# A change to a kernel

A Trainium2 kernel in Tile for eight cores. Each change is traced through the code before it is run; then its result is given, and at the end why.

## The inputs

From the reference program:

~~~python
D_MODEL = 1024
BATCH = 1
SEQ = 2048
DEPTH = 1
HEAD_DIM = 64
ATTN_WIDTH = 3 * D_MODEL // 4
N_ATTN_HEADS = ATTN_WIDTH // HEAD_DIM
CONV_WIDTH = D_MODEL - ATTN_WIDTH
MIX_WIDTH = ATTN_WIDTH + CONV_WIDTH
IN_WIDTH = 4 * ATTN_WIDTH + 4 * CONV_WIDTH
CONV_K = 3
DILATED_PATTERNS = ((128, 1), (512, 4), (2048, 16))
BLOCK = 128
ROPE_THETA = 10000.0
NORM_EPS = 1e-6
kernel_name = "hybrid_dilated_attn_shortconv_layer"
_drawn_inputs = setup_float32
def setup_float32(seed: int = 0) -> dict:
    key = jax.random.key(0)
    ks = jax.random.split(key, 6)
    x = jax.random.normal(ks[0], (BATCH, SEQ, D_MODEL), jnp.float32)
    norm_pre_g = 1.0 + 0.01 * jax.random.normal(ks[1], (D_MODEL,), jnp.float32)
    w_in = jax.random.normal(ks[2], (D_MODEL, IN_WIDTH), jnp.float32) * D_MODEL ** -0.5
    conv_w = jax.random.normal(ks[3], (CONV_K, CONV_WIDTH), jnp.float32) * CONV_K ** -0.5
    w_out = jax.random.normal(ks[4], (MIX_WIDTH, D_MODEL), jnp.float32) * MIX_WIDTH ** -0.5
    norm_post_g = 1.0 + 0.01 * jax.random.normal(ks[5], (D_MODEL,), jnp.float32)
    return {"x": x, "norm_pre_g": norm_pre_g, "w_in": w_in, "conv_w": conv_w,
            "w_out": w_out, "norm_post_g": norm_post_g}
def setup_float32(seed=0):
    import zlib
    import numpy as np
    out = dict(_drawn_inputs(seed))
    spreads = {}
    factors = {'norm_pre_g': 3.561, 'norm_post_g': 7.66}
    for name, (base, spread) in spreads.items():
        noise = np.random.default_rng([zlib.crc32(name.encode()), seed]).standard_normal(out[name].shape)
        drawn = base * np.exp(spread * noise) if base else spread * noise
        out[name] = __import__('jax').numpy.asarray(drawn.astype(out[name].dtype))
    for name, factor in factors.items():
        out[name] = (out[name] * factor).astype(out[name].dtype)
    return out
def setup_inputs():
    return {k: jnp.asarray(v).astype(jnp.bfloat16) for k, v in setup_float32(0).items()}
~~~

## The kernel

This version passes the check below. Parts that the changes do not touch are left out, as marked.

~~~python
import numpy as np
import ml_dtypes
from concourse import mybir
import concourse.bass as bass
BF = mybir.dt.bfloat16
F32 = mybir.dt.float32
ACTF = mybir.ActivationFunctionType
ALU = mybir.AluOpType
NPBF = ml_dtypes.bfloat16
SHIFT = 24.0
LO, HI = float(NPBF(np.exp(-70.0))), float(NPBF(np.exp(70.0)))
def input_shard_spec():
    return {}
def _consts():
    pos = np.arange(2048, dtype=np.float64)
    inv = 10000.0 ** (-np.arange(32, dtype=np.float64) * 2.0 / 64)
    ang = inv[:, None] * pos[None, :]
    cos = np.tile(np.cos(ang), (4, 1))
    s = np.sin(ang)
    sin = np.concatenate([-s, s, -s, s], 0)
    cs = np.stack([cos, sin], 1).astype(NPBF)
    perm = np.zeros((128, 128))
# ... lines 23 to 27 left out
    def masks(q1, q4):
        on = (q4[None] - k) % 4 == 0
        return [k <= q1[None], (k <= q4[None]) * (1 + on), k >= q1[None], (k >= q4[None]) * 1 + on, on]
# ... lines 31 to 47 left out
    hm[0, 0:2] = 0.0
    return cs, sq, maskb, sel.astype(NPBF), pair, hm
def _exact_consts():
    ang = np.arange(2048, dtype=np.float64)[:, None] * (10000.0 ** (-np.arange(32, dtype=np.float64) * 2.0 / 64))[None]
    c, s = np.cos(ang), np.sin(ang)
    rp = np.concatenate([c, c, -s, s], 1).astype(np.float32)
    qi = np.arange(128)[:, None]
    kj = np.arange(256)[None]
    ok = (qi + 128 - kj >= 0) & (qi + 128 - kj <= 128)
    mk = np.stack([ok, ok & (kj >= 128)], 0)
    return rp, np.where(mk, 0.0, -1e30).astype(np.float32), np.eye(128).astype(NPBF)
def exact_path(tc, ins, out):
# ... lines 60 to 62 left out
    qkv = nc.dram_tensor("e_qkv", [2048, 2304], BF)
    gz = nc.dram_tensor("e_gz", [2048, 1280], F32)
    uz = nc.dram_tensor("e_uz", [2050, 256], F32)
    num = nc.dram_tensor("e_num", [3, 2048, 768], F32)
    md = nc.dram_tensor("e_md", [3, 2048, 24], F32)
    with tc.sbuf_pool(name="ec", bufs=1) as ec:
        idn = ec.tile([128, 128], BF, name="e_idn")
        nc.sync.dma_start(out=idn[:], in_=id_d[:, :])
        g8 = ec.tile([128, 1024], BF, name="e_g")
        nc.sync.dma_start(out=g8[:], in_=ins["norm_pre_g"].rearrange("(o d) -> o d", o=1).broadcast_to([128, 1024]))
        gp = ec.tile([128, 1024], BF, name="e_gp")
        nc.sync.dma_start(out=gp[:], in_=ins["norm_post_g"].rearrange("(o d) -> o d", o=1).broadcast_to([128, 1024]))
        cw = ec.tile([128, 3, 256], BF, name="e_cw")
        for j in range(3):
            nc.sync.dma_start(out=cw[:, j, :], in_=ins["conv_w"][j:j + 1, :].broadcast_to([128, 256]))
        mh = ec.tile([128, 1], F32, name="e_mh")
        nc.vector.memset(mh[:], -0.5)
        zr = ec.tile([2, 256], F32, name="e_zr")
        nc.vector.memset(zr[:], 0.0)
        nc.sync.dma_start(out=uz[0:2, :], in_=zr[:])
        def rms(wkp, xt):
            sq = wkp.tile([128, 1024], F32, name="e_sq")
            ss = wkp.tile([128, 1], F32, name="e_ss")
            nc.scalar.activation(sq[:], xt, ACTF.Square, accum_out=ss[:])
            nc.vector.tensor_scalar(ss[:], ss[:], 1.0 / 1024, 1e-6, op0=ALU.mult, op1=ALU.add)
            nc.gpsimd.tensor_tensor(ss[:], ss[:], mh[:], op=ALU.pow)
            return ss
        def silu(wkp, z, n, name):
            th = wkp.tile([128, n], F32, name=name)
            nc.scalar.activation(th[:], z, ACTF.Tanh, scale=0.5)
            nc.vector.tensor_scalar(th[:], th[:], 0.5, 0.5, op0=ALU.mult, op1=ALU.add)
            nc.vector.tensor_tensor(th[:], th[:], z, op=ALU.mult)
            return th
        with tc.sbuf_pool(name="e1", bufs=1) as e1, tc.psum_pool(name="ep1", bufs=2) as ep:
            wi = e1.tile([128, 8, 4096], BF, name="e_wi")
            nc.sync.dma_start(out=wi[:], in_=ins["w_in"].rearrange("(k p) e -> p k e", p=128))
            with tc.For_i(0, 16, 1) as i:
                r0 = i * 128
                xt = e1.tile([128, 1024], BF, name="e_x")
                nc.sync.dma_start(out=xt[:], in_=x[bass.ds(r0, 128), :])
                rp = e1.tile([128, 4, 32], F32, name="e_rp")
                nc.sync.dma_start(out=rp[:], in_=rp_d[bass.ds(r0, 128), :].rearrange("p (a f) -> p a f", a=4))
                rs = rms(e1, xt[:])
                h = e1.tile([128, 1024], BF, name="e_h")
                nc.vector.scalar_tensor_tensor(h[:], xt[:], rs[:], g8[:], op0=ALU.mult, op1=ALU.mult)
                hT = e1.tile([128, 8, 128], BF, name="e_hT")
                for k in range(8):
                    tp = ep.tile([128, 128], BF, name="e_tp")
                    nc.tensor.transpose(tp[:], h[:, 128 * k:128 * k + 128], idn[:])
                    nc.vector.tensor_copy(hT[:, k, :], tp[:])
                z = e1.tile([128, 4096], F32, name="e_z")
                for e in range(8):
                    ps = ep.tile([128, 512], F32, name="e_ps")
# ... lines 116 to 118 left out
                ro = e1.tile([128, 2304], BF, name="e_ro")
                zv = z[:, 0:1536].rearrange("p (h a f) -> p h a f", a=2, f=32)
                t1 = e1.tile([128, 24, 2, 32], F32, name="e_t1")
                t2 = e1.tile([128, 24, 2, 32], F32, name="e_t2")
# ... lines 123 to 128 left out
                go = e1.tile([128, 1280], F32, name="e_go")
# ... lines 130 to 133 left out
                u = e1.tile([128, 256], F32, name="e_u")
                nc.vector.tensor_tensor(u[:], z[:, 3072:3328], z[:, 3584:3840], op=ALU.mult)
                nc.sync.dma_start(out=uz[bass.ds(r0 + 2, 128), :], in_=u[:])
        for pi, d in enumerate((1, 4, 16)):
            with tc.sbuf_pool(name=f"e2_{d}", bufs=1) as e2, tc.psum_pool(name=f"ep2_{d}", bufs=2) as ep:
                nb = 16 // d
                with tc.For_i(0, 16, 1) as u:
# ... lines 141 to 143 left out
                    def rows(t, s, c0, c1):
                        return t[bass.ds(s, 128, d), c0:c1]
                    mk = e2.tile([128, 256], F32, name="e_mk")
# ... lines 147 to 149 left out
                    qc = e2.tile([128, 2304], BF, name="e_qc")
                    nc.sync.dma_start(out=qc[:], in_=rows(qkv, cur, 0, 2304))
                    kp = e2.tile([128, 1536], BF, name="e_kp")
                    nc.sync.dma_start(out=kp[:], in_=rows(qkv, prv, 768, 2304))
                    nm = e2.tile([128, 768], F32, name="e_nm")
                    mo = e2.tile([128, 24], F32, name="e_mo")
                    for h2 in range(6):
                        tp = ep.tile([128, 3, 128], BF, name="e_tq")
                        for j, src in enumerate((qc[:, 128 * h2:128 * h2 + 128], kp[:, 128 * h2:128 * h2 + 128], qc[:, 768 + 128 * h2:896 + 128 * h2])):
                            nc.tensor.transpose(tp[:, j, :], src, idn[:])
                        qk = e2.tile([128, 3, 128], BF, name="e_qk")
                        nc.vector.tensor_copy(qk[:], tp[:])
                        for hh in range(2):
                            hd = 2 * h2 + hh
                            pr = slice(64 * hh, 64 * hh + 64)
                            sp_ = ep.tile([128, 256], F32, name="e_sp")
                            nc.tensor.matmul(sp_[:], qk[pr, 0, :], qk[pr, 1:3, :].rearrange("p a k -> p (a k)"), start=True, stop=True)
                            s = e2.tile([128, 256], F32, name="e_s")
                            nc.vector.scalar_tensor_tensor(s[:], sp_[:], 0.125, mk[:], op0=ALU.mult, op1=ALU.add)
                            nc.vector.reduce_max(mo[:, hd:hd + 1], s[:], axis=mybir.AxisListType.X)
                            ng = e2.tile([128, 1], F32, name="e_ng")
                            nc.vector.tensor_scalar(ng[:], mo[:, hd:hd + 1], -1.0, None, op0=ALU.mult)
                            p = e2.tile([128, 256], BF, name="e_p")
                            nc.scalar.activation(p[:], s[:], ACTF.Exp, bias=ng[:], accum_out=mo[:, 12 + hd:13 + hd])
                            pt = ep.tile([128, 2, 128], BF, name="e_pt")
                            for j in range(2):
                                nc.tensor.transpose(pt[:, j, :], p[:, 128 * j:128 * j + 128], idn[:])
                            pT = e2.tile([128, 2, 128], BF, name="e_pT")
                            nc.vector.tensor_copy(pT[:], pt[:])
                            op_ = ep.tile([128, 64], F32, name="e_op")
# ... lines 180 to 184 left out
        with tc.sbuf_pool(name="e3", bufs=1) as e3, tc.psum_pool(name="ep3", bufs=2) as ep:
            wo = e3.tile([128, 8, 1024], BF, name="e_wo")
            nc.sync.dma_start(out=wo[:], in_=ins["w_out"].rearrange("(k p) d -> p k d", p=128))
            with tc.For_i(0, 16, 1) as i:
                r0 = i * 128
                nm = e3.tile([128, 3, 768], F32, name="e_nm3")
                mo = e3.tile([128, 3, 24], F32, name="e_mo3")
# ... lines 192 to 194 left out
                go = e3.tile([128, 1280], F32, name="e_go3")
                nc.sync.dma_start(out=go[:], in_=gz[bass.ds(r0, 128), :])
                us = e3.tile([128, 3, 256], F32, name="e_us")
                for j in range(3):
                    nc.sync.dma_start(out=us[:, j, :], in_=uz[bass.ds(r0 + j, 128), :])
                xt = e3.tile([128, 1024], BF, name="e_x3")
                nc.sync.dma_start(out=xt[:], in_=x[bass.ds(r0, 128), :])
                mx = e3.tile([128, 12], F32, name="e_mx")
                nc.vector.tensor_tensor(mx[:], mo[:, 0, 0:12], mo[:, 1, 0:12], op=ALU.max)
                nc.vector.tensor_tensor(mx[:], mx[:], mo[:, 2, 0:12], op=ALU.max)
                w = e3.tile([128, 3, 12], F32, name="e_w")
                D = e3.tile([128, 12], F32, name="e_D")
                t = e3.tile([128, 12], F32, name="e_t")
# ... lines 208 to 216 left out
                o = e3.tile([128, 12, 64], F32, name="e_o")
# ... lines 218 to 225 left out
                mix = e3.tile([128, 1024], BF, name="e_mix")
# ... lines 227 to 232 left out
                mT = e3.tile([128, 8, 128], BF, name="e_mT")
                for k in range(8):
                    tp = ep.tile([128, 128], BF, name="e_tp3")
                    nc.tensor.transpose(tp[:], mix[:, 128 * k:128 * k + 128], idn[:])
                    nc.vector.tensor_copy(mT[:, k, :], tp[:])
                y = e3.tile([128, 1024], F32, name="e_y")
                for hf in range(2):
                    ps = ep.tile([128, 512], F32, name="e_ps3")
# ... lines 241 to 245 left out
                ot = e3.tile([128, 1024], BF, name="e_ot")
                nc.vector.tensor_tensor(ot[:], y[:], xt[:], op=ALU.add)
                nc.sync.dma_start(out=out[bass.ds(r0, 128), :], in_=ot[:])
def kernel(tc, ins, outs):
    nc = tc.nc
    out = outs[0][0]
    with tc.sbuf_pool(name="fl", bufs=1) as fl:
        bsum = fl.tile([1, 1], F32, name="bsum")
        bint = fl.tile([1, 1], mybir.dt.int32, name="bint")
        main_path(tc, ins, out, bsum, bint)
        bad = nc.values_load(bint[:], min_val=0, max_val=1)
        with tc.If(bad != 0):
            exact_path(tc, ins, out)
def main_path(tc, ins, out, bsum, bint):
# ... lines 260 to 265 left out
    pid = nc.sync.partition_id()
    pidg = nc.gpsimd.partition_id()
    pidv = nc.vector.partition_id()
    parv = (pidv % 2) * 32
# ... lines 270 to 277 left out
    ):
        xo = sb.tile([128, 2, 1024], BF, name="xo")
# ... lines 280 to 283 left out
        xh = sb.tile([8, 1024], BF, name="xh")
        hm = sb.tile([8, 1], F32, name="hm")
        cs = sb.tile([128, 2, 2048], BF, name="cs")
        sq = sb.tile([128, 2, 128], BF, name="sq")
# ... lines 288 to 290 left out
        g8 = sb.tile([14, 128], BF, name="g8")
        nc.sync.dma_start(out=g8[0:8, :], in_=ins["norm_pre_g"].rearrange("(k p) -> k p", k=8))
        nc.sync.dma_start(out=g8[8:14, :], in_=conv_w.rearrange("j (a p) -> (j a) p", p=128))
        wgc = sb.tile([128, 8, 1792], BF, name="wgc")
# ... lines 295 to 297 left out
        wqkv = sb.tile([128, 3, 8, 128], BF, name="wqkv")
        offa = nc.s_assert_within(pid * 128 - ((pid + 2) // 8) * 192, 0, 704, skip_runtime_bounds_check_because="pid is in range(8)")
        offb = (pid // 2) * 128 + 64
        def load_qkv(m):
            for o_ in (offa, offb):
                c_ = 0 if o_ is offa else 64
                nc.sync.dma_start(out=wqkv[:, m, :, c_:c_ + 64],
                                  in_=w_in[:, bass.ds(o_ + 768 * m, 64)].rearrange("(k p) e -> p k e", p=128))
        load_qkv(1)
# ... lines 307 to 309 left out
        wu = sb.tile([128, 512], BF, name="wu")
        nc.vector.memset(wu[:], 0.0)
        mh = sb.tile([128, 1], F32, name="mh")
        nc.vector.memset(mh[:], -0.5)
        nsh = sb.tile([128, 1], F32, name="nsh")
        nc.vector.memset(nsh[:], -SHIFT)
        one8 = sb.tile([8, 1], F32, name="one8")
        nc.vector.memset(one8[:], 1.0)
        V1 = sb.tile([128, 16, 192], BF, name="V1")
        V4 = sb.tile([128, 16, 192], BF, name="V4")
        nc.gpsimd.memset(V1[:, :, 64:128], 1.0)
        ho = sb.tile([128, 2, 1024], BF, name="ho")
        tl = sb.tile([1, 1], F32, name="tl")
        nc.scalar.activation(tl[:], mh[0:1, :], ACTF.Exp)
        for i in range(10):
            wps = pst.tile([128, 1024], F32, name="s")[:, 0:512]
            nc.tensor.matmul(wps[:], wu[:, 0:128], wu[:], start=True, stop=True)
        ssq = [sb.tile([128, 1], F32, name=f"ss{a}") for a in range(2)]
        rr = [sb.tile([128, 1], F32, name=f"rr{a}") for a in range(2)]
        for a in range(2):
            nc.scalar.activation(ho[:, a, :], xo[:, a, :], ACTF.Square, accum_out=ssq[a][:])
            nc.vector.tensor_scalar(rr[a][:], ssq[a][:], 1.0 / 1024, 1e-6, op0=ALU.mult, op1=ALU.add)
            nc.gpsimd.tensor_tensor(rr[a][:], rr[a][:], mh[:], op=ALU.pow)
            nc.vector.tensor_scalar(ho[:, a, :], xo[:, a, :], rr[a][:], None, op0=ALU.mult)
        gps = pst.tile([128, 14], BF, name="s")
        nc.tensor.transpose(gps[:], g8[:], ident[0:14, 0:14])
        gT = sb.tile([128, 8], F32, name="gT")
        nc.vector.tensor_copy(gT[:], gps[:, 0:8])
        cwT = sb.tile([128, 6], F32, name="cwT")
        nc.vector.tensor_scalar(cwT[:], gps[:, 8:14], 0.5, None, op0=ALU.mult)
        hT = sb.tile([128, 8, 4, 66], BF, name="hT")
        for a in range(2):
            for k4 in range(2):
                tp = pst.tile([128, 4, 128], BF, name="s") if a else pm.tile([128, 4, 128], BF, name="mm")
# ... lines 344 to 354 left out
        ev = [sb.tile([128, 8, 512], BF, name=f"ev{t}") for t in range(4)]
        rc = [None] + [sb.tile([128, 8, 64], BF, name=f"rc{t}") for t in range(1, 4)]
        rq = [sb.tile([128, 8, 32], BF, name=f"rq{u}") for u in range(2)]
        dn = [None] + [sb.tile([8, 96], BF, name=f"dn{t}") for t in range(1, 4)]
        dq = [sb.tile([8, 64 - 32 * u], BF, name=f"dq{u}") for u in range(2)]
        bad8 = sb.tile([1, 8, 5], BF, name="bad8")
        badc = sb.tile([8, 5], F32, name="badc")
        with tc.collective(replica_groups=[list(range(8))],
                           shared_outs=[e[:] for e in ev + rc[1:] + dn[1:] + rq + dq + [bad8]], sems=15) as cc:
            gate_p = sb.tile([1, 4], BF, name="gate_p")
            gate_t = sb.tile([1, 32], BF, name="gate_t")
            mb = sb.tile([128, 960], BF, name="mb")
            sel = sb.tile([8, 14, 128], BF, name="sel")
            pair = sb.tile([128, 2, 128], F32, name="pair")
            wo = sb.tile([128, 8, 1024], BF, name="wo")
            gp = sb.tile([128, 512], BF, name="gp")
            xr = sb.tile([128, 3, 512], BF, name="xr")
            gq = sb.tile([128, 256], BF, name="gq")
            xq = sb.tile([128, 2, 256], BF, name="xq")
            mq = sb.tile([128, 2, 192], BF, name="mq")
            def gather(t):
                n = cc.remote_dma_broadcast_einops(ev[t][:], hT[:, :, t, 2:66], remote_sem=cc.sems[t],
                                                   repeat="R p k f -> S p k (R f)")
                cc.wait_inc(cc.sems[t], n, acquire=[ev[t][:]])
            def load_rope(eng, h):
                eng.dma_start(out=cs[:, :, 512 * h:512 * h + 512], in_=cs_d[:, :, 512 * h:512 * h + 512])
            def load_w(eng, a, b):
                eng.dma_start(out=wgc[:, :, a:b], in_=wgc_src[:, :, a:b])
            def load_wo(a):
                nc.sync.dma_start(out=wo[:, a:a + 4, :], in_=w_out.rearrange("(k p) d -> p k d", p=128)[:, a:a + 4, :])
            def load_out():
                nc.sync.dma_start(out=pair[:], in_=pair_d[:, :, :])
                for h in range(2):
                    nc.sync.dma_start(out=gp[64 * h:64 * h + 64, :], in_=ins["norm_post_g"][512 * h:512 * h + 512].rearrange("(o d) -> o d", o=1).broadcast_to([64, 512]))
                    nc.sync.dma_start(out=xr[64 * h:64 * h + 64, :, :],
                                      in_=x[512:2048, :].rearrange("(t n) d -> n t d", t=3)[bass.ds(pid * 64, 64), :, 512 * h:512 * h + 512])
            def load_last():
                nc.sync.dma_start(out=mq[:], in_=mb_d.rearrange("u p f -> p u f")[:, :, 0:192])
                for h in range(4):
                    nc.sync.dma_start(out=gq[32 * h:32 * h + 32, :], in_=ins["norm_post_g"][256 * h:256 * h + 256].rearrange("(o d) -> o d", o=1).broadcast_to([32, 256]))
                    nc.sync.dma_start(out=xq[32 * h:32 * h + 32, :, :],
                                      in_=x[bass.ds(pid * 64, 64), 256 * h:256 * h + 256].rearrange("(u i) d -> i u d", u=2))
            ssh = sb.tile([8, 1], F32, name="ssh")
            hh = sb.tile([8, 1024], BF, name="hh")
            rh = sb.tile([8, 1], F32, name="rh")
            def halo():
                nc.scalar.activation(hh[:], xh[:], ACTF.Square, accum_out=ssh[:])
                nc.vector.tensor_scalar(rh[:], ssh[:], 1.0 / 1024, 1e-6, op0=ALU.mult, op1=ALU.add)
                nc.gpsimd.tensor_tensor(rh[:], rh[:], mh[0:8, :], op=ALU.pow)
                nc.vector.tensor_scalar(hh[:], xh[:], rh[:], hm[:], op0=ALU.mult, op1=ALU.mult)
            def halo_t():
                tph = pst.tile([128, 8, 8], BF, name="s")
                for k in range(8):
                    nc.tensor.transpose(tph[:, k, :], hh[:, 128 * k:128 * k + 128], ident[0:8, 0:8])
                nc.vector.tensor_tensor(hT[:, :, :, 0:2], tph[:].rearrange("p k (t i) -> p k t i", t=4),
                                        gT[:].unsqueeze(2).unsqueeze(3).to_broadcast([128, 8, 4, 2]), op=ALU.mult)
            sg = sb.tile([128, 6, 256], BF, name="sg")
            hTo = hT[:, :, :, 2:66]
            def silu2(dst, ps):
                th = w1.tile([128, 256], F32, name="th")
                nc.scalar.activation(th[:], ps, ACTF.Tanh, scale=0.5)
                nc.vector.scalar_tensor_tensor(dst, th[:], 1.0, ps, op0=ALU.add, op1=ALU.mult)
            def gate(i):
                ps = pst.tile([128, 1024], F32, name="s")[:, 0:512]
                for k in range(8):
                    nc.tensor.matmul(ps[:, 0:256], wgc[:, k, 128 * i:128 * i + 128], hTo[:, k], start=(k == 0), stop=(k == 7))
                silu2(sg[:, i, :], ps[:, 0:256])
            cv = sb.tile([128, 2, 256], BF, name="cv")
            def conv(a):
                def proj(c, halo):
                    ps = pm.tile([128, 512], F32, name="mm")
                    n = 264 if halo else 256
                    for k in range(8):
                        nc.tensor.matmul(ps[:, 0:n], wgc[:, k, 768 + 256 * c + 128 * a:768 + 256 * c + 128 * a + 128],
                                         hT[:, k] if halo else hTo[:, k], start=(k == 0), stop=(k == 7))
                    return ps[:, 0:n]
                ch = proj(0, True)
                chs = w1.tile([128, 264], F32, name="chs")
# ... lines 433 to 435 left out
                u = w1.tile([128, 4, 66], F32, name="u")
                nc.vector.tensor_tensor(u[:].rearrange("p t i -> p (t i)"), chs[:], c_c, op=ALU.mult)
                y = w1.tile([128, 4, 64], F32, name="y")
# ... lines 439 to 443 left out
                y2 = w1.tile([128, 256], F32, name="y2")
# ... lines 445 to 447 left out
                sgc = w1.tile([128, 256], F32, name="sgc")
# ... lines 449 to 451 left out
            K = sb.tile([128, 2048], BF, name="K")
            Qs = [sb.tile([128, 512], BF, name=f"Q{t}") for t in range(4)]
            def proj_pieces(t):
                def pr(m):
                    ps = pm.tile([128, 512], F32, name="mm")
                    for k in range(8):
                        nc.tensor.matmul(ps[:], wqkv[:, m, k, :], ev[t][:, k, :], start=(k == 0), stop=(k == 7))
                    z = wk.tile([128, 512], BF, name="z")
                    nc.scalar.activation(z[:], ps[:], ACTF.Copy)
                    t1 = wk.tile([128, 512], BF, name="t1")
                    nc.vector.tensor_tensor(t1[:], z[:], cs[:, 0, 512 * t:512 * t + 512], op=ALU.mult)
                    return z, t1
                def rot(z, t1):
                    pr_ = pst.tile([128, 1024], F32, name="s")[:, 0:512] if t < 3 else pm.tile([128, 512], F32, name="mm")
                    nc.tensor.matmul(pr_[:], perm, z[:], start=True, stop=True)
                    t2 = wk.tile([128, 512], BF, name="t2")
                    nc.vector.tensor_tensor(t2[:], pr_[:], cs[:, 1, 512 * t:512 * t + 512], op=ALU.mult)
                    return t1, t2
                zk = pr(1)
                yield
                pv = pst.tile([128, 1024], F32, name="s")[:, 0:512] if t < 3 else pm.tile([128, 512], F32, name="mm")
                def vv(j):
                    for k in range(8):
                        nc.tensor.matmul(pv[:, 128 * j:128 * j + 128], ev[t][:, k, 128 * j:128 * j + 128], wqkv[:, 2, k, :],
                                         start=(k == 0), stop=(k == 7))
                vv(0)
# ... lines 478 to 493 left out
                Q = Qs[t]
# ... lines 495 to 507 left out
            def pads(s_, n):
                for _ in range(n):
                    nc.tensor.matmul(s_[:, 0:512], wu[:, 0:128], wu[:], start=True, stop=True)
            def attn_pieces(t):
                Q = Qs[t]
                oA = po.tile([128, 512], F32, name="oA")
                oB = po.tile([128, 256], F32, name="oB")
                first = [True, True]
                QA, QB, KA, KB = Q[0:64, :], Q[64:128, :], K[0:64, :], K[64:128, :]
                def scores(blocks, nA, m, aoff, moff):
                    n, nB = len(blocks), nA // 2
                    s_ = pst.tile([128, 1024], F32, name="s")
# ... lines 520 to 523 left out
                    p = pp.tile([128, 768], BF, name="p")
# ... lines 525 to 530 left out
                def pvs(p, blocks, nA, m):
                    nB = nA // 2
                    for i, (ks, vt, qa, qb) in enumerate(blocks):
                        nc.tensor.matmul(oA[:, qa], vt[0:m, 0:128], p[0:m, nA * i:nA * i + nA], start=first[0], stop=False, skip_group_check=True)
                        first[0] = False
                    for i, (ks, vt, qa, qb) in enumerate(blocks):
                        nc.tensor.matmul(oB[:, qb], vt[0:m, 64:192], p[0:m, 512 + nB * i:512 + nB * (i + 1)], start=first[1], stop=False, skip_group_check=True)
                        first[1] = False
                S_ = slice
                c0 = 4 * t
                def d1(bs, d):
                    return [(S_(128 * (b - d), 128 * (b - d) + 128), V1[:, b - d, :], S_(128 * (b - c0), 128 * (b - c0) + 128), S_(64 * (b - c0), 64 * (b - c0) + 64)) for b in bs]
                def d4(tk):
                    return [(S_(512 * tk + r, 512 * tk + 512, 4), V4[:, 4 * tk + r, :], S_(r, 512, 4), S_(r, 256, 4)) for r in range(4)]
# ... lines 545 to 557 left out
                tA = wk.tile([128, 512], BF, name="tA")
                tB = wk.tile([128, 256], BF, name="tB")
# ... lines 560 to 568 left out
            def out_pieces(t):
                cl = wk.tile([8, 96], BF, name="cl")
                nc.vector.tensor_scalar(cl[:], dn[t][:], LO, HI, op0=ALU.max, op1=ALU.min)
                rdb = wk.tile([8, 96], BF, name="rdb")
                with nc.allow_low_precision("bf16 reciprocal of a bf16 sum"):
                    nc.vector.reciprocal(rdb[:], cl[:])
                nc.vector.tensor_copy(rc[t][64:128, 4:6, :], rc[t][0:64, 6:8, :])
                m1 = wk.tile([128, 6, 64], BF, name="m1")
                nc.vector.tensor_tensor(m1[:], rc[t][:, 0:6, :], sg[:, :, 64 * t:64 * t + 64], op=ALU.mult)
                yield
                rb = pm.tile([128, 6, 64], F32, name="mm")
                for i in range(6):
                    nc.tensor.matmul(rb[:, i, :], sel[:, i, :], rdb[:, 0:64], start=True, stop=(i >= 4), skip_group_check=True)
                    if i < 4:
                        for p in range(2):
                            nc.tensor.matmul(rb[:, i, 32 * p:32 * p + 32], sel[:, 6 + 2 * i + p, :], rdb[:, 64:96], start=False, stop=(p == 1), skip_group_check=True)
                mx = wk.tile([128, 6, 64], BF, name="mx")
                nc.vector.tensor_tensor(mx[:], m1[:], rb[:], op=ALU.mult)
                yield
                yp = pm.tile([128, 512], F32, name="mm")
                for i in (6, 7, 0, 1, 2, 3, 4, 5):
                    lhs = mx[:, i, :] if i < 6 else cv[:, i - 6, 64 * t:64 * t + 64]
                    for h in range(2):
                        nc.tensor.matmul(yp[64 * h:64 * h + 64, :], lhs, wo[:, i, 512 * h:512 * h + 512], start=(i == 6), stop=(i == 5), skip_group_check=True)
                ne = wk.tile([8, 96], BF, name="ne")
                nc.vector.scalar_tensor_tensor(ne[:], cl[:], 1.0, dn[t][:], op0=ALU.mult, op1=ALU.not_equal, accum_out=badc[:, t - 1:t])
                jk = w1.tile([128, 512], BF, name="jk")
                sy = wk.tile([128, 1], F32, name="sy")
                nc.scalar.activation(jk[:], yp[:], ACTF.Square, accum_out=sy[:])
                yield
                f0 = wk.tile([128, 512], BF, name="f0")
                nc.vector.tensor_tensor(f0[:], yp[:], gp[:], op=ALU.mult)
                p1 = pm.tile([128, 1], F32, name="mm")
                nc.tensor.matmul(p1[:], pair[:, 0, :], sy[:], start=True, stop=True)
                ry = wk.tile([128, 1], F32, name="ry")
                nc.vector.tensor_scalar(ry[:], p1[:], 1.0 / 1024, 1e-6, op0=ALU.mult, op1=ALU.add)
                nc.gpsimd.tensor_tensor(ry[:], ry[:], mh[:], op=ALU.pow)
                yield
                fo = wk.tile([128, 512], BF, name="fo")
                nc.vector.scalar_tensor_tensor(fo[:], f0[:], ry[:], xr[:, t - 1, :], op0=ALU.mult, op1=ALU.add)
                n = cc.remote_dma_broadcast_einops(ev[t][:], fo[:], remote_sem=cc.sems[8 + t], repeat="R p f -> S p R f")
                cc.wait_inc(cc.sems[8 + t], n, acquire=[ev[t][:]])
                yield
            def store(t):
                for h in range(2):
                    nc.sync.dma_start(out=out[512 * t:512 * t + 512, 512 * h:512 * h + 512].rearrange("(r i) d -> i r d", i=64),
                                      in_=ev[t][64 * h:64 * h + 64])
            def attn_last():
                Q = Qs[0]
                KA, KB, QB = K[0:64, :], K[64:128, :], Q[64:128, :]
                acc = {}
                def scores(u, blocks, m, moff):
                    n, nq = len(blocks), 64
                    res = []
                    sides = [(KA, Q[0:64, 256 * u:256 * u + 256], mq[0:m, u, moff:moff + nq])]
                    if u == 0:
                        sides.append((KB, QB, mb[0:m, moff:moff + nq]))
                    k = len(sides)
                    s_ = pst.tile([128, 1024], F32, name="s")
                    pads(s_, npad[0])
                    for i, (ks, vt, qb) in enumerate(blocks):
                        for j, (k_, q_, _) in enumerate(sides):
                            nc.tensor.matmul(s_[0:m, 512 * j + nq * i:512 * j + nq * i + nq], k_[:, ks], q_[:, qb], start=True, stop=True)
                    p = pp.tile([128, 768], BF, name="p")
                    pv = p[0:m, 0:512].rearrange("p (s q) -> p s q", s=2)[:, 0:k, 0:n * nq]
                    nc.scalar.activation(pv, s_[0:m, :].rearrange("p (s q) -> p s q", s=2)[:, 0:k, 0:n * nq], ACTF.Exp, scale=0.125, bias=nsh[0:m, :])
                    for j, (_, _, mk) in enumerate(sides):
                        a = p[0:m, 256 * j:256 * j + n * nq].rearrange("p (b q) -> p b q", b=n)
                        nc.vector.tensor_tensor(a, a, mk.unsqueeze(1).to_broadcast([m, n, nq]), op=ALU.mult)
                        res.append(p[:, 256 * j:256 * j + 256])
                    return res
                def pvs(ps, u, blocks, m):
                    nq = 64
                    for side, p in enumerate(ps):
                        key = (u, side)
                        if key not in acc:
                            acc[key] = [po.tile([128, 512 if side == 0 else 256], F32, name="oA" if side == 0 else "oB"), True]
                        o = acc[key]
                        for i, (ks, vt, qb) in enumerate(blocks):
                            nc.tensor.matmul(o[0][:, qb], vt[0:m, 64 * side:64 * side + 128], p[0:m, nq * i:nq * i + nq],
                                             start=o[1], stop=False, skip_group_check=True)
                            o[1] = False
                def send(u):
                    tA = wk.tile([128, 512], BF, name="tA")
                    nc.vector.tensor_copy(tA[0:65, 0:256], acc[(u, 0)][0][0:65, 0:256])
                    s_ = cc.sems[4 if u == 0 else 13]
                    n = cc.remote_dma_broadcast_einops(rq[u][0:64], tA[0:64, 0:256], remote_sem=s_, rearrange="R p (S f) -> S p R f")
                    n += cc.remote_dma_broadcast_einops(dq[u][:, 0:32], tA[64:65, 0:256], remote_sem=s_, rearrange="R p (S f) -> S (R p) f")
                    if u == 0:
                        tB = wk.tile([128, 256], BF, name="tB")
                        nc.scalar.activation(tB[:], acc[(0, 1)][0][:], ACTF.Copy)
                        n += cc.remote_dma_broadcast_einops(rq[0][64:128], tB[64:128, :], remote_sem=s_, rearrange="R p (S f) -> S p R f")
                        n += cc.remote_dma_broadcast_einops(dq[0][:, 32:64], tB[0:1, :], remote_sem=s_, rearrange="R p (S f) -> S (R p) f")
                        cc.wait_inc(s_, n, acquire=[rq[0][:], dq[0][:]])
                    else:
                        cc.wait_inc(s_, n, acquire=[rq[1][0:64], dq[1][:]])
                S_ = slice
                def d1(bs, d):
                    return [(S_(128 * (b - d), 128 * (b - d) + 128), V1[:, b - d, :], S_(64 * b, 64 * b + 64)) for b in bs]
                def d4(tk):
                    return [(S_(512 * tk + r, 512 * tk + 512, 4), V4[:, 4 * tk + r, :], S_(r, 256, 4)) for r in range(4)]
                kinds = [(d1(range(4), 0), 128, 0), (d1(range(1, 4), 1), 128, 128), (d4(0), 128, 64)]
                jobs = [(u,) + k for u in range(2) for k in kinds]
                ps = {}
                for i in range(len(jobs) + 2):
                    if i < len(jobs):
                        ps[i] = scores(*jobs[i])
                    if i >= 2:
                        pvs(ps.pop(i - 2), *jobs[i - 2][:3])
                    if i == len(kinds) + 1:
                        send(0)
                    if i == len(jobs) + 1:
                        send(1)
                    if i >= 1:
                        yield
            def out_last(u):
                w = 64 - 32 * u
                cl = wk.tile([8, 96], BF, name="cl")
                nc.vector.tensor_scalar(cl[:, 0:w], dq[u][:], LO, HI, op0=ALU.max, op1=ALU.min)
                if u == 0:
                    rdl.append(sb.tile([8, 96], BF, name="rdl"))
                rd = rdl[0]
                with nc.allow_low_precision("bf16 reciprocal of a bf16 sum"):
                    nc.vector.reciprocal(rd[:, 64 * u:64 * u + w], cl[:, 0:w])
                nc.vector.tensor_copy(m1x[u][64:128, :, :], rq[u][0:64, 6:8, :])
                m1 = wk.tile([128, 6, 64], BF, name="m1")
                c_ = slice(32 * u, 32 * u + 32)
                nc.vector.tensor_tensor(m1[0:64, :, 0:32], rq[u][0:64, 0:6, :], sg[0:64, :, c_], op=ALU.mult)
                nc.vector.tensor_tensor(m1[64:128, 0:4, 0:32], rq[0][64:128, u::2, :], sg[64:128, 0:4, c_], op=ALU.mult)
                nc.vector.tensor_tensor(m1[64:128, 4:6, 0:32], m1x[u][64:128, :, :], sg[64:128, 4:6, c_], op=ALU.mult)
                yield
                rb = pm.tile([128, 6, 32], F32, name="mm")
                for i in range(6):
                    nc.tensor.matmul(rb[:, i, :], sel[:, i, :], rd[:, 64 * u:64 * u + 32], start=True, stop=(i >= 4), skip_group_check=True)
                    if i < 4:
                        nc.tensor.matmul(rb[:, i, :], sel[:, 6 + 2 * i + u, :], rd[:, 32:64], start=False, stop=True, skip_group_check=True)
                mx = wk.tile([128, 6, 64], BF, name="mx")
                nc.vector.tensor_tensor(mx[:, :, 0:32], m1[:, :, 0:32], rb[:], op=ALU.mult)
                yield
                yp = pm.tile([128, 256], F32, name="mm")
                for i in (6, 7, 0, 1, 2, 3, 4, 5):
                    lhs = mx[:, i, 0:32] if i < 6 else cv[:, i - 6, c_]
                    for h in range(4):
                        nc.tensor.matmul(yp[32 * h:32 * h + 32, :], lhs, wo[:, i, 256 * h:256 * h + 256], start=(i == 6), stop=(i == 5), skip_group_check=True,
                                         tile_position=(0, 32 * h))
                ne = wk.tile([8, 96], BF, name="ne")
                nc.vector.scalar_tensor_tensor(ne[:, 0:w], cl[:, 0:w], 1.0, dq[u][:], op0=ALU.mult, op1=ALU.not_equal, accum_out=badc[:, 3 + u:4 + u])
                if u:
                    bp = pm.tile([1, 5], F32, name="mm")
                    nc.tensor.matmul(bp[:], one8[:], badc[:], start=True, stop=True)
                jk = w1.tile([128, 512], BF, name="jk")
                sy = wk.tile([128, 1], F32, name="sy")
                nc.scalar.activation(jk[:, 0:256], yp[:], ACTF.Square, accum_out=sy[:])
                f0 = wk.tile([128, 512], BF, name="f0")
                nc.vector.tensor_tensor(f0[:, 0:256], yp[:], gq[:], op=ALU.mult)
                yield
                p1 = pm.tile([128, 1], F32, name="mm")
                nc.tensor.matmul(p1[:], pair[:, 1, :], sy[:], start=True, stop=True)
                ry = wk.tile([128, 1], F32, name="ry")
                nc.vector.tensor_scalar(ry[:], p1[:], 1.0 / 1024, 1e-6, op0=ALU.mult, op1=ALU.add)
                nc.gpsimd.tensor_tensor(ry[:], ry[:], mh[:], op=ALU.pow)
                fo = wk.tile([128, 512], BF, name="fo")
                nc.vector.scalar_tensor_tensor(fo[:, 0:256], f0[:, 0:256], ry[:], xq[:, u, :], op0=ALU.mult, op1=ALU.add)
                n = cc.remote_dma_broadcast_einops(last(u), fo[:, 0:256], remote_sem=cc.sems[8 if u == 0 else 14], repeat="R p f -> S p R f")
                cc.wait_inc(cc.sems[8 if u == 0 else 14], n, acquire=[last(u)])
                if u:
                    bs = sb.tile([1, 5], BF, name="bs")
                    nc.vector.tensor_copy(bs[:], bp[:])
                    n = cc.remote_dma_broadcast_einops(bad8[:], bs[:], remote_sem=cc.sems[12], repeat="R p f -> S p R f")
                    cc.wait_inc(cc.sems[12], n, acquire=[bad8[:]])
                    nc.vector.tensor_reduce(bsum[:], bad8[:].rearrange("p r f -> p (r f)"), axis=mybir.AxisListType.X, op=ALU.add)
                    nc.vector.tensor_scalar(bint[:], bsum[:], 0.0, None, op0=ALU.is_gt)
                yield
            rdl = []
            m1x = [sb.tile([128, 2, 32], BF, name=f"m1x{u}") for u in range(2)]
            def last(u):
                return ev[0][:].rearrange("p r f -> p (r f)")[:, 2048 * u:2048 * u + 2048].rearrange("p (r f) -> p r f", r=8)
            def store_last(u):
                for h in range(4):
                    nc.sync.dma_start(out=out[0:512, 256 * h:256 * h + 256].rearrange("(r v i) d -> i v r d", v=2, i=32)[:, u],
                                      in_=last(u)[32 * h:32 * h + 32])
            with tc.manual_schedule(engines={mybir.EngineType.PE, mybir.EngineType.Pool, mybir.EngineType.SP, mybir.EngineType.DVE, mybir.EngineType.Activation}):
                A = [attn_last()] + [attn_pieces(t) for t in range(1, 4)]
                P = [proj_pieces(t) for t in range(4)]
                O = [out_pieces(t) for t in range(1, 4)]
                H = [out_last(0), out_last(1)]
                C = [conv(a) for a in range(2)]
                env = {f"{n}{i + b}": g for n, b, gs in (("A", 0, A), ("P", 0, P), ("O", 1, O), ("H", 0, H), ("C", 0, C)) for i, g in enumerate(gs)}
                def warm(n):
                    for i in range(n):
                        wps = pst.tile([128, 1024], F32, name="s")[:, 0:512]
                        nc.tensor.matmul(wps[:], wu[:, 0:128], wu[:], start=True, stop=True)
                def run(order):
                    for w in order.split():
                        if w[0] == "G":
                            gate(int(w[1]))
                        elif w == "W":
                            warm(1)
                        else:
                            next(env[w])
                gather(0)
                nc.sync.dma_start(out=gate_t[:], in_=hT[0:1, 7, 0, 2:34])
                load_qkv(2)
                load_qkv(0)
                load_rope(nc.sync, 0)
                halo()
                nc.gpsimd.tensor_copy(gate_p[:], wqkv[0:1, 2, 7, 124:128])
                gather(1)
                gather(2)
                gather(3)
                run("G0 G1 G2 P0 P0 P0 P0")
                for h in range(1, 4):
                    load_rope(nc.sync, h)
                nc.gpsimd.dma_start(out=mb[:], in_=mb_d[bass.ds(pidg % 2, 1), :, :].rearrange("o p f -> p (o f)"))
                load_w(nc.sync, 768, 1280)
                run("P1 P0 P1 P1 P1")
                halo_t()
                load_w(nc.sync, 1280, 1792)
                run("P2 P1 P2 P2 P2")
                load_w(nc.sync, 384, 768)
                nc.sync.dma_start(out=sel[:], in_=sel_d[:, :, :])
                load_wo(4)
                load_wo(0)
                load_out()
                load_last()
                run("C0 P2 A1 C0 A1 C0 A1 C0 A1 C1 A1 C1 A1")
                run("C1 A2 C1 G3 A2 P3 A2 G4 P3 A2 G5 P3 A2 O1 P3 A2 O1 P3 O1 A2")
                run("A3 O1 A3 O1")
                store(1)
                run("A3 A3 O2 A3 O2 A3 O2 A3 A3")
                run("O2 A0 O2 A0")
                store(2)
                npad[0] = 1
                run("A0 O3 A0 O3 A0 O3 A0 O3 A0 O3")
                store(3)
                run("W H0 W W H0 W H0 H0")
                store_last(0)
                warm(4)
                run("H1")
                warm(1)
                run("H1")
                warm(1)
                run("H1 H1")
                store_last(1)
                left = {k: len(list(g)) for k, g in env.items()}
                assert not any(left.values()), left
~~~

## The check

Each version is built for the chip and then run in the instruction-level simulator with its race detector on. The run must end, and the outputs must be finite and agree with the reference within bounds. A version can fail by a data race, a semaphore race, a deadlock, NaN or inf, wrong values, a read of memory that it has not written, or a refusal by the build. The simulator fills memory that was never written with NaN and refuses most reads of bytes that still belong to an earlier tile. Tile gives a tile its slot at its first write; tiles of one tag take their slots in the order in which the code first writes them, while other ready work may be reordered; a deadlock over slots is found when the kernel is built.

## Change 1, to the kernel above

~~~diff
--- before.py
+++ after.py
@@ -771,14 +771,16 @@
                 load_qkv(2)
                 load_qkv(0)
                 load_rope(nc.sync, 0)
+                nc.sync.dma_start(out=gate_t[:], in_=wqkv[0:1, 0, 7, 96:128])
+                for h in range(1, 4):
+                    load_rope(nc.sync, h)
                 halo()
                 nc.gpsimd.tensor_copy(gate_p[:], wqkv[0:1, 2, 7, 124:128])
                 gather(1)
+                nc.gpsimd.tensor_copy(gate_p[:], ev[1][0:1, 7, 508:512])
                 gather(2)
                 gather(3)
                 run("G0 G1 G2 P0 P0 P0 P0")
-                for h in range(1, 4):
-                    load_rope(nc.sync, h)
                 nc.gpsimd.dma_start(out=mb[:], in_=mb_d[bass.ds(pidg % 2, 1), :, :].rearrange("o p f -> p (o f)"))
                 load_w(nc.sync, 768, 1280)
                 run("P1 P0 P1 P1 P1")
~~~

### Trace

1. The hunk has three parts.
 - Added on SP: `nc.sync.dma_start(out=gate_t[:], in_=wqkv[0:1, 0, 7, 96:128])`, touching `gate_t` [1,32] and `wqkv`.
 - `load_rope(nc.sync, h)` for h = 1..3 moves from after `run("G0 G1 G2 P0 P0 P0 P0")` to before `halo()`, touching `cs`.
 - Added on Pool: `nc.gpsimd.tensor_copy(gate_p[:], ev[1][0:1, 7, 508:512])` between `gather(1)` and `gather(2)`, touching `gate_p` [1,4], `ev[1]` and `cc.sems[1]`.
 No tile, tag, PSUM bank or semaphore is created.

2. The `gate_t` DMA. The source slice 96:128 holds 32 bf16 elements and the destination is [1,32], so 64 bytes match with no cast; a plain copy from SP is legal. Who writes wqkv[0, 0, 7, 96:128]? `load_qkv(0)` does: with m=0, the `offb` trip has c_=64 and fills columns 64:128 for every k, so 96:128 at k=7 is covered. It is issued two statements earlier. Queue order would not protect the read: the Trainium skill's DMA page says two DMAs on one queue are not ordered and the completion semaphore is needed. Both accesses name the tile `wqkv`, so Tile derives the read-after-write wait.

3. `gate_t` is also written by the earlier `in_=hT[0:1, 7, 0, 2:34]` DMA. Could the two writes overlap? Both name `gate_t`, so the write-after-write edge makes SP wait for the first. That first DMA needs only hT, computed before the collective section. Nothing printed reads `gate_t`; its contents do not reach the output.

4. The moved ropes. For h=1 the columns are 512:1024, h=2 gives 1024:1536, h=3 gives 1536:2048; `cs` is [128,2,2048], so all fit. Is there an earlier reader whose wait is lost by moving? P0 uses `cs[:, 0, 0:512]` and `cs[:, 1, 0:512]`, a disjoint range loaded by h=0. P1 reads 512:1024 later, and its edge follows the tile. `cs` has no former owner under another name, and its writes are still issued once each.

5. Can SP stall for ever now? Its added wait is for `load_qkv(0)`, which depends on DRAM and earlier SP issue. The ropes behind it depend on DRAM. `halo()` uses ACT, DVE and Pool on `xh`, `hm`, `mh`; its inputs do not come from the moved ropes. No edge runs from these back to SP's wait.

6. The Pool copy. `ev[1]` is [128,8,512]; partition 0, k=7, 508:512 is in bounds, four bf16 into four, both SBUF, so Pool may execute it. Who fills these bytes? `gather(1)` with `repeat="R p k f -> S p k (R f)"`: eight ranks of 64 columns, rank 7 giving 448:512. The read covers only rank 7's columns; does it need the others? `cc.wait_inc(cc.sems[1], n, acquire=[ev[t][:]])` counts n and acquires the whole tile, so the reader waits for all of it.

7. Does this make a cycle between cores? On each core the order is the wqkv copy, `gather(1)`, the new copy, `gather(2)`, `gather(3)`. Core 0 waits for core 7's `gather(1)`, and core 7 issues that before its own new wait. `gather(1)` needs hT, the first copy's `wqkv[.., 2, ..]` and the Pool `pow` in `halo()`; none needs an `ev` of any core. All eight sends happen, then all eight copies are released. PE meets ev[2] only at P2, after `gather(2)` has become possible. No cycle.

8. `gate_p` is written twice, both on Pool, with a tracked write-after-write. `cc.sems[1]` gets no new increment; printed sends use indices 0..3, 4, 8, 9..11, 12, 13, 14. The indices in attn_pieces are left out.

9. The new reader of `ev[1]` meets a later cross-core write: `out_pieces(1)` broadcasts `fo` into `ev[1]`. Could core B write while core A's Pool still reads? B's `fo` needs `rc[1]`/`dn[1]`, acquired from all cores. A's sends of those follow A's attention, after A1 and hence P1, P2, whose ev[2] comes from `gather(2)`s gated behind the copies. The exact send lines in attn_pieces are unprinted, but in the printed run order they come after `gather(2)`, which sits behind the copy. Pool instructions are not a barrier between Q7 cores, yet the local broadcast to `ev[1]` also carries Tile's edge on the copy. Nothing printed leaves the read open.

10. Weighing: shapes, owners and waits all close. The riskiest new access is Pool's read of `ev[1]`, closed on arrival by the `acquire=[ev[t][:]]` of `gather(1)` and on reuse by the `rc[1]`/`dn[1]` handshake. The change paces transfers without touching values; a pass is expected, with some doubt over the unprinted sends.

Verdict before the run: it passes the check (chance of passing: 86 in 100).

### Result

The version failed with a data race.

~~~text
concourse.bass_interp.WorkerRaceCondition: Worker process crashed during simulation: 1 (exit code 1), 2 (exit code 1), 3 (exit code 1), 4 (exit code 1), 5 (exit code 1), 6 (exit code 1), 7 (exit code 1)
Worker 1 raised bass_rust.RaceCondition: Multi-core race on ev1_235: prior op issued by core 0, current op issued by core 7 (detected on core 0)
WRITE(ev1_235) without proper synchronization with prior op READ(ev1_235) which is core 0 Pool instruction #11, but this WRITE is only synchronized with core 0 Pool instructions through #10.
Prior Instruction I-297 :  PL TensorCopy wait:S[Pool_88]>=5 out=[dt.bfloat16@gate_p_253_set:[[4, 1], [1, 4]]] in=[dt.bfloat16@ev1_235_set+4092:[[4096, 1], [1, 4]]]  update:S[Pool_88]++1 layer=timed_kernel
Current Instruction I-1123 :  PL RemoteDMABroadcastHostgenTriggerAnt wait:S[DVE_88]>=109 out=[dt.bfloat16@ev1_235_set:[[4096, 128], [1, 4096]]] in=[dt.bfloat16@fo_1121_set:[[512, 128], [1, 512]]] contiguous_bytes=1024 remote_sem=110 remote_sem_name=collective_9_88 local_sem_update=SyncUpdate(sync_type='semaphore', id=129, ant_name='DMAHOSTGEN1_88', update_mode='sem-add-imm', update_value=16, update_reg=None) src_stride_d=0 src_stride_i=262144 src_stride_j=0 dst_stride_s=1024 dst_stride_i=262144 dst_stride_j=0 dim_i=128 dim_j=1 dst_shared=False cce=0 cce_dtype=0 replica_group_size=8 port_peer_o [cut]
Prior Instruction Traceback:
File "kernel.py", line 255, in kernel
main_path(tc, ins, out, bsum, bint)
File "kernel.py", line 780, in main_path
nc.gpsimd.tensor_copy(gate_p[:], ev[1][0:1, 7, 508:512])
Current Instruction Traceback:
File "kernel.py", line 255, in kernel
main_path(tc, ins, out, bsum, bint)
File "kernel.py", line 798, in
~~~

## Trying a fix

The prior operation is core 0's Pool `TensorCopy`, instruction #11, reading `ev[1]`; the current one is core 7's `fo` broadcast into `ev[1]`, known to follow core 0's Pool only through #10. The message is cut after that. Step 9 counted queue position as completion: `gather(2)` stands behind the added copy but reads `hT`, so it waits for no count of the copy. Nothing later reads or writes `gate_p`, and nothing else on the way to the sends of `rc[1]` and `dn[1]` waits for the copy, hence the reply through them carries PE's and DVE's progress, not the copy's. The added Pool read set this off on any core. A repair can make an engine feeding those sends wait for the copy. DVE before P1 serves: the printed `t1` and `t2` products follow. The other gates read `wqkv` and `hT`, which no peer writes.

~~~diff
--- before.py
+++ after.py
@@ -784,4 +784,5 @@
                 nc.gpsimd.dma_start(out=mb[:], in_=mb_d[bass.ds(pidg % 2, 1), :, :].rearrange("o p f -> p (o f)"))
                 load_w(nc.sync, 768, 1280)
+                nc.vector.memset(gate_p[:], 0.0)
                 run("P1 P0 P1 P1 P1")
                 halo_t()
~~~

The memset's write-after-write edge makes DVE wait for the Pool copy. P1's `t1` and `t2`, hence likely the attention sends of `rc[1]` and `dn[1]`, follow it, so a peer's `fo` is ordered after the read. No tile, slot or semaphore is added. DVE now waits for `gather(1)`, which every core issues before its own copy, so no cycle appears. The doubt lies in the left-out send lines and in a fault hidden behind this one. Chance of passing: 88 in 100.

The patched version passed the check.

The run confirms that ordering each core's copy ahead of its DVE's later work closes the race and opens no new one; the patched version was not run on a chip. The patch cures the fault and keeps all of the change's pacing. It gives up only DVE's freedom to pass the copy, just before P1, whose first product needs `ev[1]` anyway. The link from that product to the sends rests on left-out lines, as the forecast says.

## Why change 1 failed

A push is safe only when its sender has heard, through a chain of completions, that every receiver has finished with the bytes. A remote write has no local edge on the receiver, so that chain must run through something the receiver sends. Off PE, Tile orders conflicting accesses by waits on completion counts, with a same-engine position by itself proving only issue.

Before the change the printed readers of the gathered `ev[1]` were P1's matmuls, and their results feed the K, Q and V data behind the attention sends. No printed Pool compute instruction read it.

On a chip this looks harmless and only the checker objects: the copied values reach only the unused `gate_p`, and the overwrite comes after core 0's later Pool sends and a whole attention and output stage (not run).

The trace in hindsight. Step 9 found the right pair, then closed it wrongly, although its own sentence notes that Pool instructions are not a barrier between Q7 cores. It also leaned on "the local broadcast to `ev[1]` also carries Tile's edge on the copy": that edge orders the core's own broadcast, while core 7 writes core 0's memory and is held by no local edge of core 0. Step 8 had said that `gate_p` is written twice, both times on Pool, and that was the clue: no printed access to it comes after the added copy, so no wait on `gate_p` carries the copy's completion into the sends of `rc[1]` and `dn[1]`.

Step 9's "`gather(2)`s gated behind the copies" holds for Pool issue only. Step 10 repeated the handshake as the closing line, although it covered PE's reads and not this one.

To carry over. When a change adds a local read of a buffer that peers later push into, trace a completion chain from that read to a send that the peer waits for; a read has none if nothing that leads to such a send waits for its completion, and issue order on Pool does not supply it. The result need not be used: a later write to the same output tile, as in the patch, can carry the completion.
